# A change to a kernel

A Trainium2 kernel in Tile. Each change is traced through the code before it is run; then its result is given, and at the end why.

## The inputs

From the reference program:

~~~python
D_MODEL = 1024
BATCH = 1
SEQ = 512
DEPTH = 1
F32 = jnp.float32
CHUNK = 64
N_BRANCH = 4
BRANCH_WIDTH = D_MODEL
EPS = 1e-6
SSM_HEAD_DIM = 64
SSM_HEADS = BRANCH_WIDTH // SSM_HEAD_DIM
SSM_GROUPS = 4
SSM_STATE = 128
SSM_CONV = 4
SSM_XBC = BRANCH_WIDTH + 2 * SSM_GROUPS * SSM_STATE
LRU_BLOCKS = 16
LRU_BLOCK = BRANCH_WIDTH // LRU_BLOCKS
LRU_CONV = 4
LRU_C = 8.0
RET_HEADS = 8
RET_QK_DIM = 64
RET_V_DIM = BRANCH_WIDTH // RET_HEADS
RET_QK = RET_HEADS * RET_QK_DIM
ROPE_BASE = 10000.0
RWKV_HEAD = 64
RWKV_HEADS = BRANCH_WIDTH // RWKV_HEAD
RWKV_W_LORA = 64
RWKV_A_LORA = 64
RWKV_G_LORA = 128
RWKV_IN = 3 * BRANCH_WIDTH + RWKV_W_LORA + RWKV_A_LORA + RWKV_G_LORA
RWKV_LN_EPS = 64e-5
D_FF = 256 * ((8 * D_MODEL // 3 + 255) // 256)
FFN_CONV = 3
IN_SPLITS = (BRANCH_WIDTH, SSM_XBC, SSM_HEADS,
             BRANCH_WIDTH, BRANCH_WIDTH,
             RET_QK, RET_QK, BRANCH_WIDTH, BRANCH_WIDTH,
             RWKV_IN,
             N_BRANCH * D_MODEL)
def setup_inputs(seed=0):
    out = dict(first_inputs(seed))
    for name, value in second_inputs(seed + 1).items():
        if name != "x":
            out[name + "_2"] = value
    return out
def setup_inputs(seed=0):
    import zlib
    import numpy as np
    out = dict(_drawn_inputs(seed))
    spreads = {}
    factors = {'mix_norm_2': 8.0,
     'w_in_2': 5.684,
     'a_cmp_pos_k_2': 8.0,
     'a_cmp_w1_k_2': 8.0,
     'a_cmp_w2_k_2': 8.0,
     'a_cmp_pos_v_2': 8.0,
     'a_cmp_w1_v_2': 8.0,
     'a_cmp_w2_v_2': 8.0,
     'b_sinks_2': 64.0,
     'c_q_norm_2': 8.0,
     'c_w_q_up_2': 8.0,
     'c_kv_norm_2': 8.0,
     'c_w_kv_up_2': 8.0,
     'w_branch_gate_2': 8.0,
     'w_branch_a_2': 7.421,
     'w_branch_b_2': 8.0,
     'w_branch_c_2': 8.0,
     'w_out_2': 5.061,
     'ffn_norm_2': 52.82,
     'ple_norm_2': 64.0,
     'w_ple_gate_2': 39.464,
     'p_2': 8.0,
     'w_ple_proj_2': 8.0}
    for name, (base, spread) in spreads.items():
        noise = np.random.default_rng([zlib.crc32(name.encode()), seed]).standard_normal(out[name].shape)
        drawn = base * np.exp(spread * noise) if base else spread * noise
        out[name] = __import__('jax').numpy.asarray(drawn.astype(out[name].dtype))
    for name, factor in factors.items():
        out[name] = (out[name] * factor).astype(out[name].dtype)
    return out
~~~

## The kernel

This version passes the check below. Parts that the changes do not touch are left out, as marked.

~~~python
import itertools
import math
from contextlib import ExitStack
import concourse.bass as bass
import concourse.tile as tile
from concourse import mybir
from concourse.masks import make_identity
from concourse._compat import with_exitstack
F32 = mybir.dt.float32
F32R = mybir.dt.float32r
I32 = mybir.dt.int32
AF = mybir.ActivationFunctionType
ALU = mybir.AluOpType
AX = mybir.AxisListType
PSUM = bass.MemoryType.PSUM
DRAM = bass.MemoryType.DRAM
P = 128
S = 512
D = 1024
KC = D // P
EPS = 1e-6
FF1 = 2816
NFF = FF1 // P
# ... lines 24 to 29 stand in the diff
GC = math.sqrt(2.0 / math.pi)
def _param_layout():
    sizes = [
        ("norm_mix", 8), ("ssm_conv_w", 64), ("ssm_conv_b", 16), ("ssm_norm", 8), ("ssm_d", 8),
        ("lru_conv_w", 32), ("lru_conv_b", 8), ("lru_b_a", 8), ("lru_b_i", 8), ("lru_lam", 8),
        ("ret_norm", 8), ("rwkv_mu", 26), ("rwkv_w0", 8), ("rwkv_a0", 8), ("rwkv_k_k", 8),
        ("rwkv_k_a", 8), ("rwkv_r_k", 8), ("rwkv_ln_w", 8), ("rwkv_ln_b", 8), ("norm_ffn", 8),
        ("ffn_conv_w", 132), ("ffn_conv_b", 44), ("norm_final", 8),
        ("mix_norm_2", 16), ("ffn_norm_2", 16), ("ple_norm_2", 16), ("c_q_norm_2", 4),
# ... lines 39 to 59 left out
class Unit:
    def __init__(self, b, pool, T, n, sc, keys, mask, mw, v, out, gate=None, sink=None, add=False, done=None):
        self.__dict__.update(locals())
    def scores(self):
        b, n = self.b, self.n
        pt = b.psum()
        for lo, hi, prods in self.keys:
            for i, (q, k) in enumerate(prods):
# ... lines 68 to 70 left out
    def softmax(self):
# ... lines 72 to 74 left out
        mx, sm = b.t2("a2", T), b.t2("a2", T)
        nc.vector.tensor_reduce(mx, s, axis=AX.X, op=ALU.max)
        if self.sink is None:
            b.ts(mx, mx, -self.sc)
        else:
            b.ts(mx, mx, self.sc)
            b.tt(mx, mx, self.sink, ALU.max)
            es = b.t2("a2", T)
# ... lines 83 to 85 left out
        self.P = b.pt_(self.pool, "P")
# ... lines 87 to 89 left out
        if self.sink is not None:
            b.add(sm, sm, es)
        nc.vector.reciprocal(sm, sm)
        if self.gate is not None:
            b.mul(sm, sm, self.gate)
        self.coef = sm
    def transposes(self):
        b, w = self.b, self.T * self.n
        pt = b.psum()
# ... lines 99 to 101 left out
        b.act(self.PT[:, :w], pt[:, :w], AF.Copy)
    def values(self):
        b, T = self.b, self.T
        po = b.plt()
        nb = self.n // P
        for t in range(T):
            for k in range(nb):
                b.mm(po[:, 64 * t:64 * t + 64], self.PT[:, (t * nb + k) * P:(t * nb + k + 1) * P], self.v[t][k],
                     start=k == 0, stop=k == nb - 1)
        if self.add:
            for t in range(T):
                b.stt(self.out, po[:, 64 * t:64 * t + 64], self.coef[:, t:t + 1], self.out, ALU.mult, ALU.add)
        else:
            b.mul(self.out.rearrange("p (t d) -> p t d", t=T), po[:, :64 * T].rearrange("p (t d) -> p t d", t=T),
                  self.coef[:, :, None].to_broadcast([P, T, 64]))
        if self.done is not None:
            self.done()
class B:
    def __init__(self, ctx, tc, ap):
# ... lines 121 to 123 left out
        self.wr = e(tc.tile_pool(name="wr", bufs=NWR))
        self.wh = e(tc.tile_pool(name="wh", bufs=3))
        self.tiny = e(tc.tile_pool(name="tiny", bufs=4))
        self.hp = e(tc.tile_pool(name="hp", bufs=1, reuse_waits="tile"))
        self.pj = e(tc.tile_pool(name="pj", bufs=2, space=PSUM))
        self.ps = e(tc.tile_pool(name="ps", bufs=4, space=PSUM))
        self.pl = e(tc.tile_pool(name="pl", bufs=2, space=PSUM))
        self.dr = e(tc.tile_pool(name="dr", bufs=1, space=DRAM))
        self.n = 0
    def name(self, s):
        self.n += 1
        return f"{s}{self.n}"
    def act(self, out, in_, f, bias=0.0, scale=1.0, accum=None):
        if accum is None:
            return self.nc.scalar.activation(out, in_, f, bias=bias, scale=scale)
        return self.nc.scalar.activation(out, in_, f, bias=bias, scale=scale, accum_out=accum)
    def dma(self, out, in_):
        return self.nc.sync.dma_start(out, in_)
    def mm(self, out, lhsT, rhs, start=True, stop=True):
        return self.nc.tensor.matmul(out, lhsT, rhs, start=start, stop=stop)
    def tt(self, out, a, b, op):
        return self.nc.vector.tensor_tensor(out, a, b, op=op)
    def mul(self, out, a, b):
        return self.tt(out, a, b, ALU.mult)
    def add(self, out, a, b):
        return self.tt(out, a, b, ALU.add)
# ... lines 150 to 155 left out
    def stt(self, out, a, s, b, op0=ALU.mult, op1=ALU.mult):
        return self.nc.vector.scalar_tensor_tensor(out, a, s, b, op0=op0, op1=op1)
# ... lines 158 to 160 left out
    def psum(self):
        return self.ps.tile([P, S], F32, tag="ps", name=self.name("ps"))
    def pjt(self):
        return self.pj.tile([P, S], F32, tag="pj", name=self.name("pj"))
    def plt(self):
        return self.pl.tile([P, S], F32, tag="pl", name=self.name("pl"))
    def split(self, hi, lo, src, scale=None):
# ... lines 168 to 174 left out
        raw = self.wr.tile([P, 1024], F32, tag="wr", name=self.name("wr"))
        self.dma(raw[:, :n], src)
        hi = self.wh.tile([P, 1024], F32R, tag="whi", name=self.name("whi"))
        lo = self.wh.tile([P, 1024], F32R, tag="wlo", name=self.name("wlo"), bufs=2)
# ... lines 179 to 181 left out
        (wh, wl), (xh, xl) = ws, xs
        self.mm(out, wh, xh, start=first, stop=False)
        self.mm(out, wh, xl, start=False, stop=False)
        self.mm(out, wl, xh, start=False, stop=last)
    def pmm(self, w, off, x, kc, m=P):
        (hi, lo), (xh, xl) = w, x
        pt = self.pjt()
# ... lines 189 to 192 left out
    def proj(self, src, x, kc=KC, m=P):
        return self.pmm(self.wtile(src, kc * m), 0, x, kc, m)
# ... lines 195 to 199 left out
    def rstd_rows(self, sq, dst, n=D):
        pt = self.psum()
# ... lines 202 to 210 left out
        pr = self.psum()
# ... lines 212 to 217 left out
        self.act(e, ax, AF.Exp, scale=-1.0)
# ... lines 219 to 268 left out
    def first_norm(self):
        self.new_h()
        with self.tc.tile_pool(name="n1", bufs=1, reuse_waits="tile") as pool:
# ... lines 272 to 288 left out
    def rwkv_setup(self, pool):
        nc = self.nc
        self.rk = {}
# ... lines 292 to 295 left out
        self.PC = self.cp1.tile([P, 8, 8], F32, name="PC")
        self.NPC = self.cp1.tile([P, 8, 8], F32, name="NPC")
# ... lines 298 to 317 left out
        self.act(t, ps, AF.Copy, scale=self.dpar["mu1"][:, ch:ch + 1])
# ... lines 319 to 325 left out
        self.act(self.sg, t, AF.Tanh, scale=0.5)
# ... lines 327 to 333 left out
    def rwkv_core(self, pool, p):
# ... lines 335 to 339 left out
        rk = self.rk
# ... lines 341 to 343 left out
        self.act(u, psw, AF.Tanh, bias=self.dpar["w0h"][:, p:p + 1], scale=0.5)
# ... lines 345 to 348 left out
        self.act(Pt, cum, AF.Exp, scale=-CDEC)
        self.act(cum, cum, AF.Exp, scale=CDEC)
# ... lines 351 to 355 left out
        self.act(a, psa, AF.Tanh, bias=self.dpar["a0h"][:, p:p + 1], scale=0.5)
# ... lines 357 to 359 left out
        self.act(sq, k, AF.Square, scale=self.par("rwkv_k_k", p))
# ... lines 361 to 369 left out
        KR = pool.tile([P, 8, 2, 64], F32, tag="KR", name=self.name("KR"), bufs=2)
# ... lines 371 to 375 left out
        self.act(a, a, AF.Identity, scale=self.par("rwkv_k_a", p), bias=self.dpar["ka1"][:, p:p + 1])
# ... lines 377 to 390 left out
        BO = pool.tile([P, 8, 2, 64], F32, tag="BO", name=self.name("BO"))
        KV = pool.tile([P, 8, 64], F32, tag="KV", name=self.name("KV"))
        AR = pool.tile([P, 8, 2, 64], F32, tag="AR", name=self.name("AR"))
        yield
        for hf in range(2):
            bd = self.bd[hf]
            h4 = slice(4 * hf, 4 * hf + 4)
            for src, n in ((kk, "b"), (k, "k")):
                for h in range(2):
                    q = slice(64 * h, 64 * h + 64)
                    self.mul(bd[n][q, :, q], c3(src)[q, h4], c3(cum)[q, h4])
            ps1, ps2 = self.psum(), self.psum()
            for i in range(4):
                nc.tensor.transpose(ps1[:, i * P:(i + 1) * P], bd["b"][:, i], self.ident)
            bN = pool.tile([P, 4, P], F32, tag="bN", name=self.name("bN"), bufs=2)
            self.act(bN.rearrange("p c t -> p (c t)"), ps1, AF.Copy)
            self.dma(rk["bN"][p][:, h4], bN)
# ... lines 408 to 410 left out
            self.act(kN.rearrange("p c t -> p (c t)"), ps2, AF.Copy)
            g1, g2 = self.psum(), self.psum()
            for i in range(4):
                self.mm(g1[:, i * P:(i + 1) * P], bd["b"][:, i],
                        KR[:, 4 * hf + i].rearrange("p a t -> p (a t)"))
            m = self.con["maskb"].rearrange("p (a t) -> p a t", a=2)
            g4 = lambda t: t.rearrange("p (c a t) -> p c a t", c=4, a=2)
            self.mul(AR[:, h4], g4(g1), m[:, None].to_broadcast([P, 4, 2, 64]))
            for i in range(4):
                self.mm(g2[:, i * P:(i + 1) * P], bd["k"][:, i],
                        KR[:, 4 * hf + i].rearrange("p a t -> p (a t)"))
            m = self.con["maskk"].rearrange("p (a t) -> p a t", a=2)
            for h in range(2):
                q = slice(64 * h, 64 * h + 64)
                self.mul(bd["br"][q, :, :, q], g4(g2)[q], m[q, None].to_broadcast([64, 4, 2, 64]))
            yield
            bo, kv = self.psum(), self.psum()
            for i in range(4):
                c = 4 * hf + i
# ... lines 430 to 433 left out
            self.act(BO[:, h4].rearrange("p c a t -> p (c a t)"), bo, AF.Copy)
            self.mul(KV[:, h4], kv[:, :256].rearrange("p (c t) -> p c t", c=4),
                     self.PC[:, p, h4, None].to_broadcast([P, 4, 64]))
            yield
        self.dma(rk["AR"][p], AR)
        for h in range(2):
            q = slice(64 * h, 64 * h + 64)
            self.dma(rk["A"][(2 * p + h) * 8:(2 * p + h) * 8 + 8].rearrange("c s t -> s c t"), AR[q, :, 0, :])
        self.dma(rk["BO"][p], BO)
        self.dma(rk["KV"][p], KV)
        yield
    def rwkv_inverse(self, pool):
        nc = self.nc
        T, Ad = self.rk["T"], self.rk["A"]
# ... lines 448 to 450 left out
        half = lambda b: slice(32 * b, 32 * b + 32)
# ... lines 452 to 478 left out
        q = lambda e: slice(32 * e, 32 * e + 32)
# ... lines 480 to 484 left out
        for k in range(4):
# ... lines 486 to 490 left out
            pw = self.psum()
# ... lines 492 to 494 left out
                nc.vector.tensor_copy(bw[q(e), :, q(e)], pw[q(e), :256].rearrange("p (g t) -> p g t", g=8))
            yield
            px = self.psum()
            for g in range(8):
                self.mm(px[:, 32 * g:32 * g + 32], bw[:, g], xr[:, 1, 8 * k + g])
            self.act(o[:, 8 * k:8 * k + 8].rearrange("p g t -> p (g t)"), px[:, :256], AF.Copy, scale=-1.0)
        for e in range(4):
            self.dma(rows(T[:, :32, 32:], e), o[q(e)])
# ... lines 503 to 565 stand in the diff
        mean = t8("om")
        nc.vector.tensor_reduce(mean, o, axis=AX.X, op=ALU.add)
        self.ts(mean, mean, 1.0 / 64)
        self.sub(o, o, mean[:, :, None].to_broadcast([P, 8, 64]))
        sq = pool.tile([P, 8, 64], F32, tag="osq", name=self.name("osq"))
        self.act(sq, o, AF.Square)
        ss = t8("oss")
        nc.vector.tensor_reduce(ss, sq, axis=AX.X, op=ALU.add)
# ... lines 574 to 580 stand in the diff
                self.mm(pt[q, c * 64:(c + 1) * 64], o[q, c], self.ident[q, q])
        t = pool.tile([P, S], F32, tag="ot", name=self.name("ot"))
        self.act(t, pt, AF.Identity, scale=self.par("rwkv_ln_w", p), bias=self.par("rwkv_ln_b", p))
# ... lines 584 to 590 stand in the diff
    def conv4(self, pool, ps, w, n, ch, b, tag, bufs=2, taps=4):
        t = pool.tile([P, S], F32, tag=tag, name=self.name(tag), bufs=bufs)
        col = lambda j: w[:, j * n + ch:j * n + ch + 1]
        self.act(t, ps, AF.Identity, scale=col(taps - 1), bias=b)
        for j in range(1, taps):
            self.stt(t[:, j:], ps[:, :S - j], col(taps - 1 - j), t[:, j:], ALU.mult, ALU.add)
        return t
    def lru(self, pool, c, y):
        nc = self.nc
        e = lambda tag, bufs=1: pool.tile([P, S], F32, tag=tag, name=self.name(tag), bufs=bufs)
        ps = self.proj(self.w1(26 + 2 * c + 1), self.h)
# ... lines 602 to 606 left out
        pr, pi = self.psum(), self.psum()
        self.mm(pr, wg[:, 0], xc)
        self.mm(pi, wg[:, 1], xc)
        w = e("lw")
        self.act(w, pr, AF.Tanh, bias=self.dpar["bah"][:, c:c + 1], scale=0.5)
        sp = self.dpar["sp4"][:, c:c + 1]
        self.act(w, w, AF.Identity, scale=sp, bias=sp)
        ti = e("lti")
        self.act(ti, pi, AF.Tanh, bias=self.dpar["bih"][:, c:c + 1], scale=0.5)
        self.stt(xc, ti, 1.0, xc, ALU.add, ALU.mult)
        a = e("la")
        self.act(a, w, AF.Exp, scale=-1.0)
        self.act(w, w, AF.Tanh)
        self.act(ti, a, AF.Square)
        self.stt(w, ti, 1.0, w, ALU.add, ALU.mult)
        self.act(w, w, AF.Sqrt, scale=0.25)
        self.mul(xc, xc, w)
        hs = e("lh")
        nc.vector.tensor_tensor_scan(hs, a, xc, 0.0, op0=ALU.mult, op1=ALU.add)
        yield
        pg = self.proj(self.w1(26 + 2 * c), self.h)
        g = e("lg")
        self.act(g, pg, AF.Square, scale=math.sqrt(0.044715))
        self.stt(g, g, 1.0, pg, ALU.add, ALU.mult)
        self.act(g, g, AF.Tanh, scale=GC)
        self.stt(g, g, 1.0, pg, ALU.add, ALU.mult)
        yo = e("ly", 2)
        self.stt(yo, hs, 0.5, g)
        self.dma(y[c], yo)
        yield
    def silu_gate(self, pool, ps, tag, tmp, bufs=1):
        z = pool.tile([P, S], F32, tag=tmp[0], name=self.name(tag), bufs=tmp[1])
        self.act(z, ps, AF.Copy, scale=0.5)
        t = pool.tile([P, S], F32, tag=tag, name=self.name(tag), bufs=bufs)
        self.act(t, z, AF.Tanh)
        self.stt(t, t, 1.0, z, ALU.add, ALU.mult)
        return t
    def ssm_setup(self, pool, tmp):
        nc, dr = self.nc, self.dr
        pt = self.proj(self.ap["w_dt"], self.h, m=16)
# ... lines 647 to 654 left out
        pn = self.psum()
        for b in range(4):
            nc.tensor.transpose(pn[:, b * 16:(b + 1) * 16], raw[:, b * P:(b + 1) * P], self.ident[:16, :16])
        x, ax, q1, q2, q3 = (t64("dt%d" % i) for i in range(5))
        nc.vector.tensor_copy(x, pn[:, :64])
# ... lines 660 to 665 left out
        pd = self.psum()
# ... lines 667 to 669 left out
        self.act(dA, pd[:16], AF.Copy, scale=sv[:, 3:4])
# ... lines 671 to 673 left out
        nc.vector.tensor_tensor_scan(cum, self.con["scanm"][:16], dA, 0.0, op0=ALU.mult, op1=ALU.add)
# ... lines 675 to 694 left out
        for src, dst in ((mid, self.midN), (de, self.deN)):
            pq = self.psum()
# ... lines 697 to 700 left out
        dec = pool.tile([16, 4], F32, name="sdec")
        self.add(dec, tot[:, :, 0], tot[:, :, 1])
# ... lines 703 to 710 left out
    def ssm_conv(self, pool, i, ch, tag, bufs):
        ps = self.proj(self.w1(i), self.h)
        t = self.conv4(pool, ps, self.dpar["scw"], 16, ch, self.dpar["scb"][:, ch:ch + 1], "scv", 2)
        th = pool.tile([P, S], F32, tag="stmp", name=self.name("sth"), bufs=2)
# ... lines 715 to 718 left out
    def ssm_group(self, pool, g, y):
        nc = self.nc
        base = 42 + 6 * g
        blk = lambda b: slice(b * P, (b + 1) * P)
# ... lines 723 to 728 left out
        bN = pool.tile([P, 4, P], F32, tag="sBN", name=self.name("sBN"))
# ... lines 730 to 741 left out
        for j in range(2):
            px = self.psum()
            for b in range(4):
                nc.tensor.transpose(px[:, blk(b)], xs[j][:, blk(b)], self.ident)
# ... lines 746 to 751 left out
        for b in range(3):
            pst = self.psum()
            self.mm(pst[:, :256], bN[:, b], xde[:, b].rearrange("p h e -> p (h e)"))
# ... lines 755 to 761 left out
        for j in range(2):
            ch = 2 * g + j
            py = self.plt()
            for e in range(2):
# ... lines 766 to 768 left out
                for b in range(4):
                    self.ts(row[:, blk(b)], row[:, blk(b)], self.midN[:, b, h:h + 1], 0.0, ALU.subtract, ALU.min)
                self.act(row, row, AF.Exp)
                self.mul(row, row, cb.rearrange("p b l -> p (b l)"))
                for b in range(4):
                    self.mm(py[64 * e:64 * e + 64, blk(b)], xdt[:, b, 2 * j + e], row[:, blk(b)])
            po = self.psum()
            for b in range(1, 4):
                self.mm(po[:, blk(b)], hp[:, b - 1, 2 * j:2 * j + 2].rearrange("p h e -> p (h e)"), cT[:, blk(b)])
# ... lines 778 to 781 left out
            self.stt(yt, xs[j], self.par("ssm_d", ch), py, ALU.mult, ALU.add)
            self.mul(er[:, P:], er[:, P:], po[:, P:])
            self.add(yt[:, P:], yt[:, P:], er[:, P:])
            z = self.silu_gate(pool, self.proj(self.w1(base + 4 + j), self.h), "sz", ("stmp", 2))
# ... lines 786 to 794 left out
    def rope(self, pool, ps, cos, sin, half, rows, tag, bufs=1, tmp=(("ropr", 1), ("rops", 1))):
        raw = pool.tile([P, S], F32, tag=tmp[0][0], name=self.name("rr"), bufs=tmp[0][1])
        self.act(raw[:rows], ps[:rows], AF.Copy)
# ... lines 798 to 808 left out
    def stack(self, pool, src, e, tag, bufs=1):
        t = pool.tile([P, S], F32R, tag=tag, name=self.name(tag), bufs=bufs)
        q, o = slice(64 * e, 64 * e + 64), slice(64 - 64 * e, 128 - 64 * e)
        self.act(t[q], src[q], AF.Copy)
        self.tt(t[o], src[q], t[q].bitcast(F32), ALU.subtract)
        return t
    def dup(self, pool, src, e, tag, bufs=1):
        th = pool.tile([P, S], F32R, tag=tag + "h", name=self.name(tag), bufs=bufs)
        tl = pool.tile([P, S], F32R, tag=tag + "l", name=self.name(tag), bufs=bufs)
        q, o = slice(64 * e, 64 * e + 64), slice(64 - 64 * e, 128 - 64 * e)
        self.act(th[q], src[q], AF.Copy)
        self.act(th[o], src[q], AF.Copy)
        self.tt(tl[q], src[q], th[q].bitcast(F32), ALU.subtract)
        self.tt(tl[o], src[q], th[q].bitcast(F32), ALU.subtract)
        return th, tl
    def ret_pair(self, pool, j, y):
        nc = self.nc
        base = 66 + 4 * j
        blk = lambda b: slice(b * P, (b + 1) * P)
        q = self.rope(pool, self.proj(self.w1(base), self.h), self.con["cos"], self.con["sin"], 32, P, "rq")
        yield
        k = self.rope(pool, self.proj(self.w1(base + 1), self.h), self.con["cos"], self.con["sin"], 32, P, "rk")
# ... lines 831 to 833 left out
        wv = [self.wtile(self.ap["w_rv"][2 * j + hf]) for hf in range(2)]
        for b in range(4):
            o = pv[b // 2][:, (b % 2) * 256:(b % 2) * 256 + 256]
            for kc in range(KC):
                wh, wl = wv[kc // 4]
                ws = slice((kc % 4) * 256, (kc % 4 + 1) * 256)
                self.mm3(o, (self.h[0][kc][:, blk(b)], self.h[1][kc][:, blk(b)]), (wh[:, ws], wl[:, ws]),
                         kc == 0, kc == KC - 1)
            if b % 2:
                yield
        for i in range(2):
            self.act(vN[:, 2 * i:2 * i + 2].rearrange("p b e -> p (b e)"), pv[i], AF.Copy)
        for e in range(2):
            h = 2 * j + e
            dec = pool.tile([P, S], F32, tag="rdec", name=self.name("rdec"), bufs=1)
            self.dma(dec, self.ap["ret_decay"][h])
            ks = self.stack(pool, k, e, "rks")
            qh, ql = self.dup(pool, q, e, "rqd")
            pr = pool.tile([P, 1280], F32, tag="rpr", name=self.name("rpr"))
# ... lines 853 to 862 stand in the diff
                    self.mm(py[:, blk(l)], pr[:, off[i] + (l - i) * P:off[i] + (l - i + 1) * P], vN[:, i, e * P:(e + 1) * P],
                            start=i == 0, stop=i == l)
            yield
            p3 = py.rearrange("p (b e) -> p b e", b=4)
            t4 = lambda tag: self.tiny.tile([P, 4], F32, tag=tag, name=self.name(tag))
            mean = t4("rm")
            nc.vector.tensor_reduce(mean, p3, axis=AX.X, op=ALU.add)
            self.ts(mean, mean, 1.0 / P)
# ... lines 871 to 878 left out
            self.mul(yc, yc, rs[:, :, None].to_broadcast([P, 4, P]))
            pt = self.psum()
            for b in range(4):
                nc.tensor.transpose(pt[:, blk(b)], yc[:, b], self.ident)
            g = self.silu_gate(pool, self.proj(self.w1(base + 2 + e), self.h), "rg", ("rops", 1))
            self.stt(g, pt, self.par("ret_norm", h), g)
            self.dma(y[h], g)
            yield
# ... lines 887 to 893 stand in the diff
            self.dma(t, y[c])
# ... lines 895 to 906 stand in the diff
            else:
                self.stt(th, th, 1.0, pb, ALU.add, ALU.mult)
                self.add(self.merged[j], self.merged[j], th)
            yield
    def norm_in(self, pool, c, x, w, acc, tag="nsq", bufs=2):
        if c == 0:
            self.act(acc, x, AF.Square)
        else:
# ... lines 915 to 917 left out
        if w is not None:
# ... lines 919 to 922 left out
    def spill(self):
        return self.dr.tile([KC, P, S], F32, name=self.name("xs"))
    def out_proj(self, pool, w, m, xres, gain, g0, tag="xr", bufs=4):
        self.new_h()
        acc = pool.tile([P, S], F32, tag=tag, name=self.name("acc"), bufs=bufs)
        xs = self.spill()
        for j in range(KC):
            po = self.proj(w[j], m)
            xr = pool.tile([P, S], F32, tag=tag, name=self.name("xr"), bufs=bufs)
            self.dma(xr, xres[j])
            self.add(xr, po, xr)
            self.dma(xs[j], xr)
            self.norm_in(pool, j, xr, self.par(gain, g0 + j), acc, tag, bufs)
        self.new_row(acc)
        self.x = xs
    def ffn(self, up, down, conv, pool, done, mid=None):
        groups = ((0, 8), (8, 16), (16, 22))
        t2 = lambda tag, bufs=2: pool.tile([P, S], F32, tag=tag, name=self.name(tag), bufs=bufs)
        xa = [pool.tile([P, S], F32, tag="xa", name=self.name("xa"), bufs=KC) for _ in range(KC)]
        fw, fb = PAR["ffn_conv_w"][0], PAR["ffn_conv_b"][0]
        def ups(q):
            lo, hi = groups[q]
            g = tuple([pool.tile([P, S], F32R, tag=t, name=self.name(t), bufs=16) for _ in range(lo, hi)]
                      for t in ("gh", "gl"))
            for c in range(lo, hi):
                pv = self.proj(up[2 * c], self.h)
                v = t2("fv")
# ... lines 950 to 952 left out
                pg = self.proj(up[2 * c + 1], self.h)
                z = t2("fg")
                self.mul(z, pg, self.row)
                th = t2("fth")
                if conv:
                    z = self.conv4(pool, z, self.dpar["fcw"], 44, NFF + c, self.dpar["fcb"][:, NFF + c:NFF + c + 1],
                                   "fcg", 1, 3)
                    self.act(th, z, AF.Tanh)
                else:
                    self.act(th, z, AF.Tanh, scale=0.5)
                self.stt(th, th, 1.0, z, ALU.add, ALU.mult)
                self.mul(th, th, v)
                self.split(g[0][c - lo], g[1][c - lo], th, scale=None if conv else 0.5)
            return g
        def downs(q, g):
            lo, hi = groups[q]
            for j in range(KC):
                pt = self.proj(down[j][:, lo * P:hi * P], g, kc=hi - lo)
# ... lines 971 to 976 left out
        if mid is not None:
# ... lines 978 to 983 left out
    def embeddings(self, pool):
        self.emb = [self.spill() for _ in range(2)]
        for i in range(2):
            ph, pl = [], []
            for u in range(2):
                t = pool.tile([P, S], F32, tag="fv", name=self.name("pT"), bufs=2)
                self.dma(t, self.ap["pT"][i][:, u])
                ph.append(pool.tile([P, S], F32R, tag="gh", name=self.name("ph"), bufs=16))
                pl.append(pool.tile([P, S], F32R, tag="gl", name=self.name("pl"), bufs=16))
                self.split(ph[u], pl[u], t)
            for j in range(KC):
                pp = self.proj(self.ap["w_pp"][KC * i + j], (ph, pl), 2)
                t = pool.tile([P, S], F32, tag="fg", name=self.name("fg"), bufs=2)
                self.act(t, pp, AF.Copy)
                self.dma(self.emb[i][j], t)
                yield
    def mid_norm(self, pool, xa, acc):
        row = pool.tile([P, S], F32, name="mrow")
        fill = self.embeddings(pool)
        self.rstd_rows(acc, row)
        for _ in range(4):
            next(fill)
# ... lines 1006 to 1008 left out
        for c in range(KC):
            self.stt(xa[c], xa[c], self.par("norm_final", c), row)
            self.dma(self.x[c], xa[c])
            self.norm_in(pool, c, xa[c], self.par("mix_norm_2", c), acc2)
            next(fill)
        _drain(fill)
        self.new_row(acc2)
    def block1(self, dbg=None):
        tc = self.tc
        ys = [self.dr.tile([KC, P, S], F32, name=f"y{m}") for m in range(4)]
        def drain(g):
            for _ in g:
                pass
        def chain(gs):
            for g in gs:
                yield from g
        def weave(main, fill, ratio):
            n, live = 0.0, True
            for _ in main:
                n += 1.0 / ratio
                while live and n >= 1.0:
                    live = next(fill, self) is not self
                    n -= 1.0
            return fill
        with tc.tile_pool(name="r1", bufs=1, reuse_waits="tile") as pool, tc.tile_pool(name="lr", bufs=1, reuse_waits="tile") as lp:
# ... lines 1034 to 1036 left out
            drain(self.rwkv_proj(pool, 0))
            for p in range(8):
                fill = chain(([self.rwkv_proj(pool, p + 1)] if p < 7 else []) + [self.lru(lp, p, ys[1])])
                drain(weave(self.rwkv_core(pool, p), fill, R1W))
        with tc.tile_pool(name="sm", bufs=1, reuse_waits="tile") as sp, ExitStack() as st:
            with tc.tile_pool(name="s0", bufs=1, reuse_waits="tile") as tmp:
                self.ssm_setup(sp, tmp)
            ip = st.enter_context(tc.tile_pool(name="iv", bufs=1, reuse_waits="tile"))
            rp = st.enter_context(tc.tile_pool(name="rt", bufs=1, reuse_waits="tile"))
            fill = chain([f for g in range(4) for f in (self.ssm_group(sp, g, ys[0]), self.ret_pair(rp, g, ys[2]))])
            inv = self.rwkv_inverse(ip)
            drain(weave(inv, fill, 1.0))
            drain(fill)
            ssrow = self.cp1.tile([P, S], F32, name="ssrow")
            self.rstd_rows(self.ssacc, ssrow)
        with tc.tile_pool(name="bp", bufs=1, reuse_waits="tile") as bp:
            self.xp = bp
# ... lines 1054 to 1088 stand in the diff
            def done(j, x):
                self.norm_in(pool, j, x, None, acc)
                xa.append(x)
            if dbg:
                for m in range(4):
                    self.dma(dbg["y%d" % m], ys[m])
                self.dma(dbg["xa"], self.x)
            self.ffn(self.ap["ffn_up"], self.ap["ffn_down"], True, pool, done, lambda: self.rope_tables(pool))
# ... lines 1097 to 1112 left out
    def rope_tables(self, tmp):
# ... lines 1114 to 1116 left out
        pos = tmp.tile([P, S], F32, name="posf")
        nc.vector.tensor_copy(pos, pi32)
# ... lines 1119 to 1122 left out
        for _ in range(3):
            q = 2.0 ** (math.floor(math.log2(rest)) - 9)
            parts.append(math.floor(rest / q) * q)
            rest -= parts[-1]
        parts.append(rest)
        self.rope_t = {}
        for n, i in (("64", 0), ("32", 2)):
            ang = tmp.tile([P, S], F32, tag="ang", name="ang" + n)
            k = tmp.tile([P, S], F32, tag="angk", name="angk" + n)
            self.ts(ang, pos, fr[:, i:i + 1])
            for unit in (4096.0, 1.0):
                self.ts(k, ang, 1.0 / (2.0 * math.pi * unit), magic, ALU.mult, ALU.add)
                self.ts(k, k, magic, unit, ALU.subtract, ALU.mult)
                for c in parts:
                    self.stt(ang, k, -c, ang, ALU.mult, ALU.add)
# ... lines 1138 to 1143 left out
            self.ts(wrap, k, math.pi, 2.0 * math.pi, ALU.is_gt, ALU.mult)
# ... lines 1145 to 1150 left out
    def rope_load(self, pool, n, row):
        out = []
        for d in self.rope_t[n]:
            t = pool.tile([P, S], F32, tag="csr", name=self.name("csr"), bufs=2)
            self.dma(t, d)
            if row is not None:
                self.mul(t, t, row)
            out.append(t)
        return out
    def t2(self, tag, n=2, bufs=12):
# ... lines 1161 to 1165 left out
    def rope2(self, pool, pt, cs, half, tag="ra", bufs=2):
        o = pool.tile([P, S], F32, tag=tag, name=self.name("ro"), bufs=bufs)
        self.act(o, pt, AF.Copy)
        sw = pool.tile([P, S], F32, tag="rb", name=self.name("rb"), bufs=2)
# ... lines 1170 to 1176 left out
    def row_evac(self, pool, pt, tag="ra", bufs=2, rows=P):
# ... lines 1178 to 1180 left out
    def to_tokens(self, pool, src, tag, rows=P, n=P, bufs=1):
        pt = self.psum()
# ... lines 1183 to 1186 left out
        self.act(t[:, :, :rows], pt[:, :4 * n].rearrange("p (b n) -> p b n", b=4)[:, :, :rows], AF.Copy)
        return t
    def compress(self, pool, i, src, kv, out):
        nc = self.nc
        pos = pool.tile([P, 2, 16], F32, tag="cpos", name=self.name("cpos"))
        self.dma(pos, self.ap["cmp_pos"][2 * i + kv])
        cc = pool.tile([P, 16, 2, 32], F32, tag="kd", name=self.name("cc"), bufs=4)
        nc.vector.memset(cc[:, :, :, 31:32], 0.0)
        for lp in range(2):
            for g in range(2):
                q = slice(64 * g, 64 * g + 64)
                v = src[q]
                v = bass.AP(tensor=v.tensor, offset=v.offset + lp, ap=[v.ap[0], [2, 16], [16, 31]])
                self.add(cc[64 * lp:64 * lp + 64, :, g, :31], v, pos[q, lp, :, None].to_broadcast([64, 16, 31]))
# ... lines 1201 to 1203 left out
            w = self.wr.tile([P, 1024], F32, tag="wr", name=self.name("wr"))
# ... lines 1205 to 1212 left out
        self.act(g, x, AF.Square, scale=math.sqrt(0.044715))
        self.stt(g, g, 1.0, x, ALU.add, ALU.mult)
        self.act(g, g, AF.Tanh, scale=GC)
        self.stt(g, g, 1.0, x, ALU.add, ALU.mult)
        yield
        pt = self.psum()
# ... lines 1219 to 1223 left out
    def attn_a_setup(self, pool, i):
# ... lines 1225 to 1227 left out
        pj = lambda c: self.proj(wi(c), self.h)
# ... lines 1229 to 1247 left out
        for g in range(2):
            kd.append([pool.tile([P, 2, S], F32R, tag="kd", name=self.name("kd"), bufs=4) for _ in range(2)])
# ... lines 1250 to 1287 left out
        self.act(gN, gl, AF.Tanh, scale=0.5)
# ... lines 1289 to 1321 left out
        pt = self.psum()
# ... lines 1323 to 1325 left out
    def attn_a(self, pool, o):
        nc, a = self.nc, self.A
        sc = 64 ** -0.5
        blk = lambda b: slice(b * P, (b + 1) * P)
        oN = self.new_on(pool)
        for j in range(4):
# ... lines 1332 to 1352 left out
            po = self.plt()
# ... lines 1354 to 1375 left out
    def attn_b_setup(self, pool, i):
        w = self.ap["w_in2"]
        pj = lambda c: self.proj(w[i * 20 + c], self.h)
# ... lines 1379 to 1388 left out
        for c in range(4):
            b["q"].append(self.dr.tile([P, S], F32, name=self.name("dq")))
# ... lines 1391 to 1393 left out
    def attn_b(self, pool, i, o):
        a = self.Bb
        sc = 64 ** -0.5
        blk = lambda b: slice(b * P, (b + 1) * P)
# ... lines 1398 to 1417 left out
    def attn_c_setup(self, pool, i):
        w = self.ap["w_in2"]
        pj = lambda c: self.proj(w[i * 20 + c], self.h)
# ... lines 1421 to 1430 left out
        for n, c0, gn in (("q", 16, "c_q_norm_2"), ("k", 18, "c_kv_norm_2")):
            xs, sq = [], []
            for u in range(2):
                x = self.row_evac(pool, pj(c0 + u))
                sq.append(pool.tile([P, S], F32, tag="rb", name=self.name("rb"), bufs=2))
# ... lines 1436 to 1441 left out
            for u in range(2):
                self.stt(xs[u], xs[u], self.par(gn, 2 * i + u), row)
                hi.append(pool.tile([P, S], F32R, tag="c%sh" % n, name=self.name("ch"), bufs=2))
                lo.append(pool.tile([P, S], F32R, tag="c%sl" % n, name=self.name("cl"), bufs=2))
# ... lines 1446 to 1449 left out
        for c in range(2):
            c_["pe"].append(self.dr.tile([P, S], F32, name=self.name("dpe")))
# ... lines 1452 to 1455 left out
    def attn_c(self, pool, i, o):
        nc, a = self.nc, self.C
        sc = 96 ** -0.5
        blk = lambda b: slice(b * P, (b + 1) * P)
# ... lines 1460 to 1511 left out
    def gates2(self, pool, i):
        for j in range(3 * KC):
            pg = self.proj(self.ap["w_bg"][i * 24 + j], self.h)
# ... lines 1515 to 1531 left out
    def block2(self):
        tc = self.tc
        with tc.tile_pool(name="cp2", bufs=1, reuse_waits="tile") as self.cp2:
# ... lines 1535 to 1537 left out
    def weave(self, main, fill, ratio):
        n, live = 0.0, True
        for _ in main:
            n += 1.0 / ratio
            while live and n >= 1.0:
                live = next(fill, self) is not self
                n -= 1.0
    def layer2(self, i, last):
        tc = self.tc
        drain, chain = _drain, _chain
        with tc.tile_pool(name="at", bufs=1, reuse_waits="tile") as pool:
            drain(self.attn_a_setup(pool, i))
            oa = self.new_o(pool)
            self.gs = []
            gates = self.gates2(pool, i)
            fill = chain([self.attn_b_setup(pool, i), self.attn_c_setup(pool, i), itertools.islice(gates, NG)])
            self.weave(self.attn_a(pool, oa), fill, 2.0)
            drain(fill)
# ... lines 1556 to 1558 left out
            fill = self.branch2(pool, i, 0, oa, gates)
            self.weave(self.attn_b(pool, i, ob), fill, 1.0)
            drain(fill)
            oc = self.new_o(pool)
            fill = self.branch2(pool, i, 1, ob, gates)
            self.weave(self.attn_c(pool, i, oc), fill, 2.2)
            drain(fill)
            drain(self.branch2(pool, i, 2, oc, gates))
# ... lines 1567 to 1572 left out
        with tc.tile_pool(name="ff2", bufs=1, reuse_waits="tile") as pool:
# ... lines 1574 to 1587 left out
            for j in range(KC):
                pg = self.proj(self.ap["w_pg"][KC * i + j], h)
# ... lines 1590 to 1592 left out
                pp = pool.tile([P, S], F32, tag="fv", name=self.name("pp"), bufs=2)
# ... lines 1594 to 1610 left out
    for _ in g:
# ... lines 1612 to 1623 left out
def tile_two_blocks(ctx: ExitStack, tc: tile.TileContext, ap):
# ... lines 1625 to 1627 left out
    with tc.tile_pool(name="cp1", bufs=1, reuse_waits="tile") as b.cp1:
# ... lines 1629 to 1631 left out
def _np_consts(np):
# ... lines 1633 to 1650 left out
    dec = np.exp(lg[:, None, None] * np.abs(lf - sp)) * (lf // 64 >= sp // 64) * 64 ** -0.5
# ... lines 1652 to 1675 left out
def _arrays(np, i):
# ... lines 1677 to 1731 left out
    pos = np.stack([np.stack([v["a_cmp_pos_" + t][l] for t in "kv"]) for l in range(2)])
    pos = pos.reshape(4, 16, 2, 64).transpose(0, 3, 2, 1)
# ... lines 1734 to 1777 left out
~~~

## The check

Each version is built for the chip and then run in the instruction-level simulator with its race detector on. The run must end, and the outputs must be finite and agree with the reference within bounds. A version can fail by a data race, a semaphore race, a deadlock, NaN or inf, wrong values, a read of memory that it has not written, or a refusal by the build. The simulator fills memory that was never written with NaN and refuses most reads of bytes that still belong to an earlier tile. Tile gives a tile its slot at its first write; tiles of one tag take their slots in the order in which the code first writes them, while other ready work may be reordered; a deadlock over slots is found when the kernel is built.

## Change 1, to the kernel above

~~~diff
--- before.py
+++ after.py
@@ -24,6 +24,9 @@
 NW2 = 3
 NWR = 3
 NG = 6
+NG1 = 4
+SLOTS = 3
+R2W = 0.7
 R1W = 1.0
 NP = {"P": 3, "PT": 2}
 CDEC = 0.5 * math.exp(-0.5)
@@ -503,63 +506,73 @@
         yield
     def rwkv_scan_setup(self, pool):
         self.zb = []
-        for i in range(2):
+        for i in range(SLOTS):
             t = {}
-            for n in ("ka", "rt", "rb", "tt"):
-                t[n] = pool.tile([P, 4, P], F32, name=f"zb_{n}{i}")
+            for n, sh in (("kr", [P, 4, 2, P]), ("rb", [P, 4, P]), ("tt", [P, 4, P])):
+                t[n] = pool.tile(sh, F32, name=f"zb_{n}{i}")
                 self.nc.gpsimd.memset(t[n], 0.0)
             self.zb.append(t)
     def rwkv_load(self, pool, p, hf):
-        rk, z = self.rk, self.zb[p % 2]
+        rk, z = self.rk, self.zb[p % SLOTS]
         h4 = slice(4 * hf, 4 * hf + 4)
         for h in range(2):
             q = slice(64 * h, 64 * h + 64)
             o = (2 * p + h) * 8 + 4 * hf
             self.dma(z["tt"][q, :, q], rk["T"][o:o + 4].rearrange("c s t -> s c t"))
-            self.dma(z["ka"][q, :, q], rk["KR"][p][q, h4, 0, :])
-            self.dma(z["rt"][q, :, q], rk["KR"][p][q, h4, 1, :])
+            self.dma(z["kr"][q, :, :, q], rk["KR"][p][q, h4])
             self.dma(z["rb"][q, :, q], rk["AR"][p][q, h4, 1, :])
-        bN = pool.tile([P, 4, P], F32, tag="sbN", name=self.name("sbN"), bufs=2)
-        BO = pool.tile([P, 4, 2, 64], F32, tag="sBO", name=self.name("sBO"), bufs=2)
-        KV = pool.tile([P, 4, 64], F32, tag="sKV", name=self.name("sKV"), bufs=2)
+        bN = pool.tile([P, 4, P], F32, tag="sbN", name=self.name("sbN"), bufs=SLOTS)
+        BO = pool.tile([P, 4, 2, 64], F32, tag="sBO", name=self.name("sBO"), bufs=SLOTS)
+        KV = pool.tile([P, 4, 64], F32, tag="sKV", name=self.name("sKV"), bufs=SLOTS)
         self.dma(bN, rk["bN"][p][:, h4])
         self.dma(BO, rk["BO"][p][:, h4])
         self.dma(KV, rk["KV"][p][:, h4])
         return z, bN, BO, KV
-    def rwkv_step(self, pool, p, c, st, ld, po):
+    def rwkv_step(self, pool, p, c, st, ld, bank):
         z, bN, BO, KV = ld
         i = c % 4
-        s64 = lambda tag, bufs=4: pool.tile([P, 64], F32, tag=tag, name=self.name(tag), bufs=bufs)
+        s64 = lambda tag: pool.tile([P, 64], F32, tag=tag, name=self.name(tag),
+                                    bufs=2 * SLOTS if tag == "st" else SLOTS + 1)
         if c == 0:
             Z = BO[:, 0, 0, :]
         else:
-            pz = self.psum()
-            self.mm(pz[:, :64], z["ka"][:, i], st)
+            pz = bank[:, 0:64]
+            self.mm(pz, z["kr"][:, i, 0], st)
             Z = s64("Z")
-            self.add(Z, pz[:, :64], BO[:, i, 0, :])
-        pu = self.psum()
-        self.mm(pu[:, :64], z["tt"][:, i], Z)
+            self.add(Z, pz, BO[:, i, 0, :])
+        pu = bank[:, 64:128]
+        self.mm(pu, z["tt"][:, i], Z)
         U = s64("U")
-        self.act(U, pu[:, :64], AF.Copy)
-        o = po[:, c * 64:(c + 1) * 64]
+        self.act(U, pu, AF.Copy)
+        ns = None
+        if c < 7:
+            if c == 0:
+                t2 = KV[:, 0]
+            else:
+                t2 = s64("t2")
+                self.stt(t2, st, self.PC[:, p, c:c + 1], KV[:, i], ALU.mult, ALU.add)
+            pn = bank[:, 128:192]
+            self.mm(pn, bN[:, i], U)
+            ns = s64("st")
+            self.stt(ns, pn, self.NPC[:, p, c:c + 1], t2, ALU.mult, ALU.add)
+        o = bank[:, 256 + 64 * i:320 + 64 * i]
         self.mm(o, z["rb"][:, i], U, start=True, stop=c == 0)
         if c:
-            self.mm(o, z["rt"][:, i], st, start=False, stop=True)
-        if c == 7:
-            return None
-        if c == 0:
-            t2 = KV[:, 0]
-        else:
-            t2 = s64("t2")
-            self.stt(t2, st, self.PC[:, p, c:c + 1], KV[:, i], ALU.mult, ALU.add)
-        pn = self.psum()
-        self.mm(pn[:, :64], bN[:, i], U)
-        ns = s64("st")
-        self.stt(ns, pn[:, :64], self.NPC[:, p, c:c + 1], t2, ALU.mult, ALU.add)
+            self.mm(o, z["kr"][:, i, 1], st, start=False, stop=True)
         return ns
-    def rwkv_half(self, o, po, ld, hf):
-        h4 = slice(4 * hf, 4 * hf + 4)
-        self.add(o[:, h4], po.rearrange("p (c t) -> p c t", c=8)[:, h4], ld[2][:, :, 1, :])
+    def rwkv_scan(self, pool, p, y):
+        o = pool.tile([P, 8, 64], F32, tag="o", name=self.name("o"), bufs=SLOTS)
+        st = None
+        for hf in range(2):
+            ld = self.rwkv_load(pool, p, hf)
+            bank = self.psum()
+            for c in range(4 * hf, 4 * hf + 4):
+                st = self.rwkv_step(pool, p, c, st, ld, bank)
+                yield
+            h4 = slice(4 * hf, 4 * hf + 4)
+            self.add(o[:, h4], bank[:, 256:].rearrange("p (c t) -> p c t", c=4), ld[2][:, :, 1, :])
+        self.rwkv_out(pool, p, o, y)
+        yield
     def rwkv_out(self, pool, p, o, y):
         nc = self.nc
         t8 = lambda tag: self.tiny.tile([P, 8], F32, tag=tag, name=self.name(tag))
@@ -574,7 +587,7 @@
         rs = t8("ors")
         self.rsqrt(rs, ss, 1.0 / 64, 64e-5)
         self.mul(o, o, rs[:, :, None].to_broadcast([P, 8, 64]))
-        pt = self.psum()
+        pt = self.plt()
         for c in range(8):
             for h in range(2):
                 q = slice(64 * h, 64 * h + 64)
@@ -584,7 +597,7 @@
         bv = pool.tile([P, S], F32, tag="obv", name=self.name("obv"))
         self.dma(bv, self.rk["bv"][p])
         self.add(t, t, bv)
-        pg = self.psum()
+        pg = self.plt()
         self.mm(pg, self.g2[:, p * P:(p + 1) * P], self.sg)
         self.mul(t, t, pg)
         self.dma(y[p], t)
@@ -853,10 +866,11 @@
             off = (0, 512, 896, 1152)
             for i in range(4):
                 n = S - i * P
+                w = max(n, 256)
                 pt = self.psum()
-                self.mm(pt[:, :n], ks[:, blk(i)], qh[:, i * P:], start=True, stop=False)
-                self.mm(pt[:, :n], ks[:, blk(i)], ql[:, i * P:], start=False, stop=True)
-                self.mul(pr[:, off[i]:off[i] + n], pt[:, :n], dec[:, :n])
+                self.mm(pt[:, :w], ks[:, blk(i)], qh[:, S - w:], start=True, stop=False)
+                self.mm(pt[:, :w], ks[:, blk(i)], ql[:, S - w:], start=False, stop=True)
+                self.mul(pr[:, off[i]:off[i] + n], pt[:, w - n:w], dec[:, :n])
             py = self.plt()
             for l in range(4):
                 for i in range(l + 1):
@@ -887,7 +901,14 @@
     def new_y(self, pool):
         return tuple([pool.tile([P, S], F32R, tag=t, name=self.name(t), bufs=KC) for _ in range(KC)]
                      for t in ("yh", "yl"))
-    def branch(self, pool, m, y, norm=None):
+    def gates1(self, pool):
+        for j in range(4 * KC):
+            pg = self.proj(self.ap["w_gate"][j], self.h)
+            th = pool.tile([P, S], F32, tag="gth", name=self.name("gth"), bufs=NG1)
+            self.act(th, pg, AF.Tanh, scale=0.5)
+            self.gs.append(th)
+            yield
+    def branch(self, pool, m, y, gates, norm=None):
         yh, yl = self.new_y(pool)
         for c in range(KC):
             t = pool.tile([P, S], F32, tag="yraw", name=self.name("yraw"), bufs=2)
@@ -895,12 +916,11 @@
             if norm is not None:
                 self.stt(t, t, self.par(norm[0], c), norm[1])
             self.split(yh[c], yl[c], t)
-            if c % 2:
+        for j in range(KC):
+            if len(self.gs) < NG1:
+                next(gates, None)
                 yield
-        for j in range(KC):
-            pg = self.proj(self.ap["w_gate"][m * KC + j], self.h)
-            th = pool.tile([P, S], F32, tag="gth", name=self.name("gth"), bufs=2)
-            self.act(th, pg, AF.Tanh, scale=0.5)
+            th = self.gs.pop(0)
             pb = self.proj(self.ap["w_branch"][m * KC + j], (yh, yl))
             if m == 0:
                 self.stt(self.merged[j], th, 1.0, pb, ALU.add, ALU.mult)
@@ -1054,35 +1074,28 @@
             self.merged = [self.xp.tile([P, S], F32, tag="x", name=self.name("mg"), bufs=KC) for _ in range(KC)]
             with tc.tile_pool(name="r2", bufs=1, reuse_waits="tile") as pool:
                 self.rwkv_scan_setup(pool)
-                fill = chain([self.branch(bp, 0, ys[0], ("ssm_norm", ssrow)), self.branch(bp, 1, ys[1]),
-                              self.branch(bp, 2, ys[2])])
+                self.gs = []
+                gates = self.gates1(bp)
+                fill = chain([itertools.islice(gates, NG1), self.branch(bp, 0, ys[0], gates, ("ssm_norm", ssrow)),
+                              self.branch(bp, 1, ys[1], gates), self.branch(bp, 2, ys[2], gates),
+                              itertools.islice(gates, NG1)])
                 def scans():
-                    for pp in range(4):
-                        prs = (2 * pp, 2 * pp + 1)
-                        pos = [self.plt(),
-                               self.plt()]
-                        os = [pool.tile([P, 8, 64], F32, tag="o", name=self.name("o"), bufs=2) for _ in prs]
-                        st = [None, None]
-                        for hf in range(2):
-                            lds = [self.rwkv_load(pool, p, hf) for p in prs]
-                            for c in range(4 * hf, 4 * hf + 4):
-                                for i, p in enumerate(prs):
-                                    st[i] = self.rwkv_step(pool, p, c, st[i], lds[i], pos[i])
-                                yield
-                            for i in range(2):
-                                self.rwkv_half(os[i], pos[i], lds[i], hf)
-                        for i, p in enumerate(prs):
-                            self.rwkv_out(pool, p, os[i], ys[3])
+                    todo, live, n = list(range(8)), [], 0
+                    while todo or live:
+                        if todo and len(live) < SLOTS and (n % 3 == 0 or not live):
+                            live.append(self.rwkv_scan(pool, todo.pop(0), ys[3]))
+                        n += 1
+                        for g in list(live):
+                            if next(g, self) is self:
+                                live.remove(g)
                         yield
-                for _ in range(6):
-                    next(fill)
-                drain(weave(scans(), fill, 1.0))
+                drain(weave(scans(), fill, R2W))
                 drain(fill)
-            drain(self.branch(bp, 3, ys[3]))
+            drain(self.branch(bp, 3, ys[3], gates))
             mh, ml = self.new_y(bp)
             for c in range(KC):
                 self.split(mh[c], ml[c], self.merged[c], scale=0.5)
-            self.out_proj(bp, self.ap["w_out"], (mh, ml), self.ap["xT"], "norm_ffn", 0)
+            self.out_proj(bp, self.ap["w_out"], (mh, ml), self.ap["xT"], "norm_ffn", 0, "gth", NG1)
         with tc.tile_pool(name="ff", bufs=1, reuse_waits="tile") as pool:
             acc = pool.tile([P, S], F32, name="acc1")
             xa = []
~~~

### Trace

1. Hunks in order.
 - Constants: `NG1 = 4`, `SLOTS = 3`, `R2W = 0.7`.
 - `rwkv_scan_setup`/`rwkv_load`: three slots instead of two. `ka` and `rt` merge into `kr` [P,4,2,P]. `sbN`, `sBO` and `sKV` get bufs 3.
 - `rwkv_step`: pz, pu, pn and the output share one `ps` bank at columns 0, 64, 128 and 256+64i. `st` gets bufs 6; Z, U and t2 stay at 4.
 - `rwkv_scan`: a per-head-pair generator with `o` bufs 3.
 - `rwkv_out`: pt and pg move from tag `ps` to tag `pl`.
 - `ret_pair`: matmul width at least 256.
 - `gates1`/`branch`: gate tiles `gth` are made ahead into `self.gs`, bufs 4.
 - `block1`: new fill chain, staggered scans, `out_proj` on tag `gth` with bufs 4.

2. Loads. `self.dma(z["kr"][q, :, :, q], rk["KR"][p][q, h4])` moves [64,4,2,64] on both sides, since KR was built as [P,8,2,64]. The partition axis stays dim 0. The destination's middle dims have steps 256 and 128, which read as one dim of 8 at step 128. `z["kr"][:, i, 0]` is the old `ka` block and `[:, i, 1]` the old `rt`. Off-diagonal blocks come from the memset, so every byte read has a writer.

3. Can scan p+3 overwrite `zb[p % 3]` while scan p still uses it? A scan makes 9 yields and stops on its tenth resume. Scan 0 starts at n=0, scan 1 at 3, scan 2 at 6; scan 0 is removed during n=9, after that trip's start test saw three live. Scan 3 starts at n=12. Scans 4 and 5 start at 15 and 18, scan 6 at 24 and scan 7 at 27. Scan p has always ended in code order before p+3 loads, and Tile tracks the accesses to the fixed tiles.

4. Shared bank: does a `start=True` damage an open output sum? The Trainium skill's PSUM page says such a matmul clears the written bits of the whole bank over its quadrants, but no data. The output pair `rb` (start) and `kr[:, i, 1]` (no start) is adjacent in code with no other matmul to that bank between. The next pz on the bank comes later, and PE runs matmuls in program order. Finished columns keep their data: chunk 0 at 256:320 survives chunk 1's clears. At c=0 the pair is one matmul with stop. The DVE and ACT reads of this bank are separated from PE writes by Tile's bank-level tracking.

5. Scan buffers. `ps` holds at most three live banks of four: on a half change the old bank's `add` is issued before the new `self.psum()`. The same `add` is the last read of the old BO, so three slots suffice for the loads. `st`: at most three held plus one being written, against six. Z, U and t2 live within one step. `rwkv_out` uses two `pl` tiles, and the scans no longer hold `pl`. No cycle over slots here.

6. `ret_pair`, i=3: n=128, w=256, rhs is `qh[:, 256:]`, and the product kept is `pt[:, 128:256]`, which is q columns 384 to 511. For i=0, w=512 and the slice is `pt[:, 0:512]`. The values match the old ones.

7. Gate pairing. `gates1` yields 32 gates in order and `branch` pops from the front, so branch m's row j gets gate 8m+j. That is correct as numbers. The question is how many `gth` tiles are live against `bufs=NG1` = 4.

8. Count by hand.
 - First `itertools.islice(gates, NG1)`: 4 made, gs length 4.
 - Branch 0, j=0: length 4, so no `next`; pop leaves 3. For j=1 to 7: `len(self.gs) < NG1` holds, one made, one popped. Made 11, consumed 8, left 3.
 - Each refill needs the slot of the gate just consumed, whose last read comes earlier in code. That is sound.
 - Branch 1: every j makes one and pops one. Made 19, consumed 16, left 3.
 - Branch 2: made 27, consumed 24, left 3 (gates 24, 25, 26).
 - Last chain member, `itertools.islice(gates, NG1)`: four more with no length test, gates 27 to 30. Made 31, gs length 7.
 All of this is issued before `drain(self.branch(bp, 3, ys[3], gates))`, because `drain(weave(scans(), fill, R2W))` empties the chain first: `weave` returns `fill`.

9. Does that close through reordering? Gates 24 to 27 take the four `gth` slots. Gate 28's write, `self.act(th, pg, AF.Tanh, scale=0.5)`, needs one of them back. Gate 24's slot is freed only after branch 3's j=0 reads `th` together with `pb`.
 That `pb` is a `pj` tile. `pj` has two slots, and its tiles are first written in code order: gates 28, 29, 30, then branch 3's `pb`. Gate 28's `pg` is released only by the act that is waiting. Gates 28 and 29 hold both `pj` slots, gate 30 cannot get one, and `pb` comes after it.
 The cycle is: act of gate 28 → slot of gate 24 → branch 3's first `pb` → a `pj` slot → act of gate 28. No weave ratio changes it, since `R2W` only moves when fill trips are issued, not how many gates are made.

10. Remaining places. In `out_proj` with tag `gth`, all tiles are [P, S] F32 with bufs 4, the same count as the old default; branch 3 would have consumed all gates by then. Space: the zb tiles grow 16 to 24 KiB per partition, the load tiles by 5 KiB, `o` by 2 KiB, `st` by 0.5 KiB, and `gth` by 4 KiB, while the 8 KiB of `xr` leaves bp. That is about +11.5 KiB; the total cannot be formed because other pools' lines are left out.

11. Weighing. The scan rewrite and the ret hunk come out sound in the printed lines. The fault is the trailing `islice(gates, NG1)`, which brings live gates to seven against four slots; there is room for one more, not four. It holds on every schedule and needs no data. The expected result is a slot deadlock found when the kernel is built. A space refusal is a lesser possibility that cannot be settled here.

Verdict before the run: it deadlocks (chance of passing: 4 in 100).

### Result

The version deadlocked.

~~~text
DeadlockException: Deadlock detected!
Tile gth1854_9844 (needed by I-9845, InstActivation from kernel.py::141) is waiting for a slot of tag 'gth' of pool 'bp' (bufs=4); all of that tag's slots are held by gth1807_9552, gth1820_9631, gth1831_9705, gth1849_9811.
Tile pj1863_9885 (needed by I-9886, InstMatmult from kernel.py::146) is waiting for a slot of tag 'pj' of pool 'pj' (bufs=2); all of that tag's slots are held by pj1853_9819, pj1858_9852.
Tile whi1898_10029 (needed by I-10031, InstActivation from kernel.py::141) is waiting for a slot of tag 'whi' of pool 'wh' (bufs=3); all of that tag's slots are held by whi1861_9881, whi1890_9963, whi1894_9996.
Tile wlo1895_9997 (needed by I-9999, InstTensorTensor from kernel.py::148) is waiting for a slot of tag 'wlo' of pool 'wh' (bufs=2); all of that tag's slots are held by wlo1862_9882, wlo1891_9964.
Tile wr1905_10093 (needed by I-10094, InstDMACopy from kernel.py::144) is waiting for a slot of tag 'wr' of pool 'wr' (bufs=3); all of that tag's slots are held by wr1893_9994, wr1897_10027, wr1901_10060.
If the tiles on a line above must be live at the same time, raise bufs= for their tag or give some of them another tag.
  line 1786, in kernel: with tile.TileContext(nc) as tc:
~~~

## Trying a fix

Steps 8 and 9 found this. gth1854 is gate 28, and its four holders are gates 24 to 27; pj1853 and pj1858 belong to gates 28 and 29, and pj1863 to gate 30. The tail may add one gate to the three left by branch 2, which fills the four `gth` slots.

~~~diff
--- before.py
+++ after.py
@@ -1079,5 +1079,5 @@
                 fill = chain([itertools.islice(gates, NG1), self.branch(bp, 0, ys[0], gates, ("ssm_norm", ssrow)),
                               self.branch(bp, 1, ys[1], gates), self.branch(bp, 2, ys[2], gates),
-                              itertools.islice(gates, NG1)])
+                              itertools.islice(gates, 1)])
                 def scans():
                     todo, live, n = list(range(8)), [], 0
~~~

The tail now makes only gate 27, so four gates are live against four slots. Branch 3 pops gate 24 before it makes gate 28, and pops the last three once the generator is empty. No tile is added. The remaining risk is a scan fault that the deadlock hid, since the deadlock stopped the build early; the printed lines show none, so a pass is likely. Chance of passing: 88 in 100.

The patched version passed the check.

The run confirms that one gate from the tail fits the four `gth` slots. The patched version was not run on a chip. The patch cures the fault for the check and gives up nothing but three gates made ahead that had no slot. The shared bank, the three scan slots and the widened matmul passed together, so no run tests any of those hunks alone. The printed lines show no other place to mend.

## Why change 1 failed

The deciding rule comes from the stated check and the message: tiles of one tag are first written in code order, and a tile beyond `bufs` waits until an earlier one is released. Before the change, each row of `branch` made its own gate and read it in that same row, so no gate waited for a later row's `pb`.

On a chip. The build stops while the instructions are being ordered, so no program exists and nothing reaches a chip.

The trace in hindsight. Steps 8 and 9 decided it: both hold, the count of seven live gates and the cycle through the two `pj` slots. Step 10's space doubt rested on left-out pool lines; the patched version leaves those sizes alone and passed, so space sufficed. That pass also agrees, in the simulator and for all of them together, with the shared bank of step 4, the slot counts of step 5 and the widened matmul of step 6. Step 2's `rk["KR"]` shape was inferred from the SBUF tile and the old indexing.

To carry over. When tiles are made ahead into a list, count the most that are live at every producer, including a trailing prefetch with no length test, against the tag's `bufs`. Then check whether the consumer needs another slot, here `pj`, that the blocked producers hold.
